# A change to a kernel

A Trainium2 kernel in raw Bass. Each change is traced through the code before it is run; then its result is given, and at the end why.

## The inputs

From the reference program:

~~~python
D_MODEL = 1024
BATCH = 1
SEQ = 512
DEPTH = 2
DEC_BATCH = 8
DEC_SEQ = 1
PAST_LEN = 4096
PAGE_SIZE = 128
MLA_HEADS = 8
Q_RANK = 384
KV_RANK = 256
NOPE_DIM = 64
ROPE_DIM = 32
V_DIM = 64
MLA_WIDTH = MLA_HEADS * V_DIM
ROPE_THETA = 10000.0
Q_BLOCK = 128
GMLP_GROUPS = 8
GMLP_CHUNK = 128
GMLP_WIDTH = 512
GMLP_GDIM = GMLP_WIDTH // GMLP_GROUPS
GLA_HEADS = 4
GLA_DK = 64
GLA_DV = 128
GLA_KW = GLA_HEADS * GLA_DK
GLA_VW = GLA_HEADS * GLA_DV
GLA_GATE_RANK = 16
GLA_TAU = 16.0
GLA_CHUNK = 64
N_BRANCH = 3
D_FF = ((8 * D_MODEL // 3 + 255) // 256) * 256
IN_SPLITS = (Q_RANK, KV_RANK, ROPE_DIM, GMLP_WIDTH, GMLP_WIDTH, GLA_KW, GLA_KW, GLA_VW,
             GLA_GATE_RANK, GLA_VW, N_BRANCH * D_MODEL)
D_IN = sum(IN_SPLITS)
kernel_name = 'hybrid_mla_gmlp_gla_decoder_step'
~~~

The reference program's inputs, by name, type and shape:

~~~text
x_prompt: float32 [1, 512, 1024]
x_sample: float32 [8, 1, 1024]
cache_ckv: float32 [2, 320, 128, 256]
cache_krope: float32 [2, 320, 128, 32]
state_gla: float32 [2, 8, 4, 64, 128]
page_table: int32 [8, 32]
g_mix: float32 [2, 1024]
w_in: float32 [2, 1024, 6320]
g_q: float32 [2, 384]
w_uq: float32 [2, 384, 8, 96]
g_kv: float32 [2, 256]
w_uk: float32 [2, 256, 8, 64]
w_uv: float32 [2, 256, 8, 64]
g_v: float32 [2, 512]
b_v: float32 [2, 512]
w_s: float32 [2, 8, 128, 128]
b_s: float32 [2, 8, 128]
w_a2: float32 [2, 16, 256]
b_a: float32 [2, 256]
g_gla: float32 [2, 128]
w_pa: float32 [2, 512, 1024]
w_pb: float32 [2, 512, 1024]
w_pc: float32 [2, 512, 1024]
w_o: float32 [2, 1024, 1024]
g_ffn: float32 [2, 1024]
w_gu: float32 [2, 1024, 5632]
w_down: float32 [2, 2816, 1024]
g_final: float32 [1024]
~~~

## The kernel

This version passes the check below. Parts that the changes do not touch are left out, as marked.

~~~python
import numpy as np
from contextlib import ExitStack
import concourse.bass as bass
from concourse import mybir
F32, F32R, BF16, I32 = mybir.dt.float32, mybir.dt.float32r, mybir.dt.bfloat16, mybir.dt.int32
ALU, ACT, AX = mybir.AluOpType, mybir.ActivationFunctionType, mybir.AxisListType
D, TP, TS, DEPTH, DEC = 1024, 512, 8, 2, 8
T, HT = TP + TS, (TP + TS) // 2
KD = D // 128
PAGE, NPG = 128, 32
H, QR, KVR, NOPE, ROPE = 8, 384, 256, 64, 32
GW, GH, GV = 512, 4, 128
DFF = 2816
KF = DFF // 128
C_Q, C_KV, C_KR, C_U, C_V = 0, 384, 640, 672, 1184
C_GQ, C_GK, C_GV, C_GA, C_GG, C_GATE = 1696, 1952, 2208, 2720, 2736, 3248
SC = float((NOPE + ROPE) ** -0.5)
NEG = -1e30
LEVELS = [16, 8, 4, 2, 1, 32, 64]
POFF = {3: 0, 0: 512, 2: 640, 1: 1024}
# ... lines 21 to 27 stand in the diff
KEY_STEP = {round(6.4 * b) - 1: b for b in range(1, 16)}
# ... lines 29 to 35 stand in the diff
VALUE_SLOT = [FIRST_SLOTS[u % 13] if u < 39 else 10 if u == 39 else LATER_SLOTS[(u - 40) % 11] for u in range(64)]
VALUE_HOLDER = [max((v for v in range(u) if VALUE_SLOT[v] == VALUE_SLOT[u]), default=None) for u in range(64)]
SLOT_LEFT = {9: "read K27", 10: "read K27", 8: "read K27", 4: "read K30", 5: "read K30", 6: "read K30", 7: "read K30",
             11: "read K31", 12: "read K31", 1: "read K31", 2: "read K31", 3: "read K31", 0: "read K31"}
PROMPT_FILLERS = {0: "v3", 1: "u0", 2: "u1", 3: "u2", 5: "u3"}
def constants():
    pos = np.concatenate([np.arange(TP), np.full(TS, NPG * PAGE)]).astype(np.float32)
    inv = np.power(np.float32(10000.0), -np.arange(16, dtype=np.float32) * np.float32(2.0) / np.float32(32.0)).astype(np.float32)
    ang = (pos[None, :] * inv[:, None]).astype(np.float32)
    cos, sin = np.cos(ang), np.sin(ang)
    cos2, sin2 = np.concatenate([cos, cos]), np.concatenate([-sin, sin])
    one = np.ones((64, T), np.float32)
    rot = np.concatenate([one, cos2, sin2, cos2, sin2, one, one[:32], cos2, sin2, one[:32]])
    rot = rot.reshape(3, 128, T).transpose(1, 0, 2).reshape(128, 3 * T)
    i = np.arange(128)
    ident = np.eye(128)
    neg = np.where(i[None, :] <= i[:, None], 0.0, NEG)
    tri = (i[:, None] <= i[None, :]).astype(np.float32)
    row, col = i[:, None] % 32, np.arange(32)[None, :]
    lev = [(row // L + 1 == col // L) & (col // L % 2 == 1) for L in LEVELS[:5]] + [row == col]
    lev = np.stack(lev, 1).reshape(128, -1)
    fold = np.zeros((128, 2, 4, ROPE))
    for d in range(32):
        for half in (0, 32):
            fold[64 + half + d, 0, :, d] = 1.0
            fold[half + d, 1, :, d] = 1.0
    row, col = i[:, None], i[None, :] % 32
    foldk = ((row == 32 + col) | (row == 64 + col)).astype(np.float32)
    new = np.full((128, 2, 8), NEG)
    for b in range(DEC):
        new[32 * (b % 4):32 * (b % 4) + 8, b // 4, b] = 0.0
    parts = {"rot": rot, "ident": ident, "neg": neg, "tri": tri, "lev": lev,
             "fold": fold.reshape(128, 256), "foldk": foldk, "new": new.reshape(128, 16)}
    return {"c_" + k: np.ascontiguousarray(v, np.float32) for k, v in parts.items()}
def gain_columns(v):
    names = ("g_mix", "g_q", "g_kv", "g_v", "b_v", "b_a", "g_gla", "g_ffn")
    per_layer = [v[n].reshape(DEPTH, -1, 128) for n in names]
    last = np.stack([v["g_final"].reshape(-1, 128)] * DEPTH)
    return np.ascontiguousarray(np.concatenate(per_layer + [last], axis=1).transpose(0, 2, 1))
def spatial_rows(v):
    bias = v["b_s"].reshape(DEPTH, 4, 2, 128).transpose(0, 2, 1, 3).reshape(DEPTH, 2, 512)
    first = v["w_s"][:, :, 0, 0].reshape(DEPTH, 4, 2).transpose(0, 2, 1)
    return np.ascontiguousarray(np.repeat(np.concatenate([bias, first], axis=2), 64, axis=1))
def host_slab(name, v, l):
    def rows(w, k0, nk, cols):
        return w[l][128 * k0:128 * (k0 + nk), cols].reshape(nk, 128, -1).transpose(1, 0, 2).reshape(128, -1)
# ... lines 82 to 125 left out
def laid_out(v):
# ... lines 127 to 134 left out
    pages = v["cache_ckv"].shape[1]
    latent = v["cache_ckv"].reshape(DEPTH, pages, PAGE // 4, 4, 2, 128).transpose(0, 1, 5, 4, 3, 2).reshape(DEPTH, pages, 128, 2 * PAGE)
    roped = v["cache_krope"].reshape(DEPTH, pages, PAGE // 4, 4, ROPE).transpose(0, 1, 3, 4, 2).reshape(DEPTH, pages, 128, PAGE // 4)
# ... lines 138 to 148 left out
class Signals:
# ... lines 150 to 160 left out
    def mark(self, key, event=None, by=1):
        sem = self.sem(key)
        self.count[key] += by
        self.last = (key, self.count[key])
        if event is not None:
            layer = -1 if event.split()[0] in ("raw", "whi", "wlo") else self.layer
            assert (layer, event) not in self.at, event
            self.at[layer, event] = self.last
        return sem, by
    def same(self, event, other):
        self.at[self.layer, event] = self.at[self.layer, other]
    def upto(self, event, layer=None):
        if not self.known:
            return self.sem("pages_loaded"), 16
        layer = self.layer if layer is None else layer
        key, value = self.known[layer, event] if (layer, event) in self.known else self.known[-1, event]
        return self.sem(key), value
# ... lines 178 to 180 left out
def plan():
# ... lines 182 to 233 left out
    for n, name in enumerate(KEY_FILLERS):
        lin(name)
        for k in range(8):
            if 8 * n + k in KEY_STEP:
                groups.extend(f"K{m}" for m, (first, _) in enumerate(KEY_BANKS) if first == KEY_STEP[8 * n + k])
# ... lines 239 to 256 left out
    for n, names in enumerate(between):
# ... lines 258 to 295 left out
def places(groups, narrow):
    at, before, held, turn = {}, {}, {}, 0
    first, used = {}, [-3, -3, -2, -2, -4, -4, -1, -1]
    for n, g in enumerate(groups):
        if prompt_banks(g):
            banks = prompt_banks(g)
        elif g[0] == "K" and g[1].isdigit():
# ... lines 303 to 324 left out
        before[g] = sorted({held[b] for b in banks if b in held}, key=groups.index)
# ... lines 326 to 344 left out
def trunk(nc, a, known):
    groups, slabs, narrow = plan()
    first_bank, before, ahead = places(groups, narrow)
    si = {n: i for i, (n, _) in enumerate(slabs)}
    NS = len(slabs)
    stack = ExitStack()
    with stack:
        S = Signals(nc, stack, known)
        mark, upto, own = S.mark, S.upto, S.own
        cursor = [(nc.sbuf_base + 31) // 32 * 32]
        top = [0]
        def sb(name, shape, dt=F32):
            size = int(np.prod(shape[1:])) * mybir.dt.size(dt)
            t = nc.alloc_sbuf_tensor_at(name, shape, dt, offset=cursor[0])
            cursor[0] += (size + 31) // 32 * 32
            top[0] = max(top[0], cursor[0])
            return t
        x_at = cursor[0]
        xT = sb("xT", [128, KD, T])
        hh, hl = sb("hh", [128, KD, T], F32R), sb("hl", [128, KD, T], F32R)
        raw_at = cursor[0]
        raw = [sb(f"raw{i}", [128, 1024]) for i in range(RAW_RING)]
        cursor[0] = raw_at
        wl = [sb(f"wl{i}", [128, 1024], F32R) for i in range(RAW_RING)]
        wh = [sb(f"wh{i}", [128, 1024], F32R) for i in range(W_RING)]
        sq_at = cursor[0]
        sq = [sb(f"sq{i}", [128, T]) for i in range(2)]
        yr = [sb(f"yr{i}", [128, T]) for i in range(2)]
        var_at = cursor[0]
        var, rs0, rs = sb("var", [128, T]), sb("rs0", [128, T]), sb("rs", [128, T])
        ones_at = cursor[0]
        ones, ident = sb("ones", [128, 128]), sb("ident", [128, 128])
        identb, negb = sb("identb", [128, 128], BF16), sb("negb", [128, 128], BF16)
        lev = sb("lev", [128, 6, 32])
        gn = sb("gn", [128, 40])
        one1 = sb("one1", [128, 1])
        ptab = sb("ptab", [1, DEC * NPG], I32)
        tri, newm = sb("tri", [128, 128]), sb("newm", [128, 2, DEC])
        ga = sb("ga", [17, T])
        fixed = cursor[0]
        vf, uf = xT[:, 0:4, :], xT[:, 4:8, :]
        brh, brl = {}, {}
        cursor[0] = x_at
        brh[1], brl[1] = sb("hbh", [128, 4, T], F32R), sb("hbl", [128, 4, T], F32R)
        cursor[0] = x_at
# ... lines 390 to 396 stand in the diff
        after_acc = cursor[0]
        cursor[0] = mix_at
        ckvf, krot = sb("ckvf", [128, 2, T]), sb("krot", [128, T])
        cqf = sb("cqf", [128, 3, T])
        cursor[0] -= 6240
        P0 = sb("P0", [128, 1280])
        cursor[0] += 6240 - 5120
        rot = sb("rot", [128, 2, T])
        assert cursor[0] <= after_acc
        cursor[0] = after_acc
        sample_at = after_acc + 4 * (288 + H * TS)
        smp_none = sb("smp_none", [8, 2, (sample_at - after_acc) // 4])
        smp = smp_none[:, 0, 0:288]
        cursor[0] = after_acc + 4 * 288
        qsf = sb("qsf", [128, H, TS])
        assert cursor[0] == sample_at
        rotk, foldk = sb("rotk", [128, T]), sb("foldk", [128, 128])
        krt = sb("krt", [128, T])
        cursor[0] = sample_at
        P1 = sb("P1", [128, 1280])
        fold = sb("fold", [128, 2, 128])
        cursor[0] += 6240 - 5120 - 1024
        queries_at = cursor[0]
        cqh, cql = sb("cqh", [128, 3, T], F32R), sb("cql", [128, 3, T], F32R)
        ckvh, ckvl = sb("ckvh", [128, 2, T], F32R), sb("ckvl", [128, 2, T], F32R)
        after_queries = cursor[0]
        cursor[0] += 8192 + 5120
        kxh = [sb(f"kxh{e}", [128, TP], F32R) for e in range(2)]
        kxl = [sb(f"kxl{e}", [128, TP], F32R) for e in range(2)]
        qxh = [sb(f"qxh{e}", [128, T], F32R) for e in range(2)]
        qxl = [sb(f"qxl{e}", [128, T], F32R) for e in range(2)]
        after_heads = cursor[0]
        vtp = sb("vtp", [128, 4, 512])
        PT = sb("PT", [128, 1280])
        mx = [sb(f"mx{i}", [128, 4]) for i in range(2)]
        nmx = [sb(f"nmx{i}", [128, 4]) for i in range(2)]
        rsum = [sb(f"rsum{i}", [128, 4]) for i in range(2)]
# ... lines 434 to 443 stand in the diff
        cursor[0] = tail_at
        wsT = sb("wsT", [128, 8, 128])
        bsb, w00 = sb("bsb", [128, 4, 128]), sb("w00", [128, 4])
        cursor[0] = tail_at
        gsig = [sb(f"gsig{i}", [128, T]) for i in range(2)]
        gtmp = sb("gtmp", [128, T])
        sn8, kn = sb("sn8", [128, 2, DEC]), sb("kn", [128, 3, DEC])
        cursor[0] = sample_at
        cursor[0] += 1024
        zz3 = sb("zz3", [128, TP])
        ATd = [sb("ATd0", [128, 2, 4, 32])]
        Oacc = sb("Oacc", [128, 2, KVR])
        assert cursor[0] <= queries_at
        cursor[0] = queries_at
# ... lines 458 to 464 stand in the diff
        after_ring = cursor[0]
        cursor[0] = queries_at
        vpg = [sb(f"vpg{i}", [128, 4, KVR]) for i in range(V_SLOTS)]
        after_values = cursor[0]
        pT = [sb("pT0", [128, 4, 128])]
        pTn = sb("pTn", [8, 2, 128])
        assert cursor[0] <= after_ring
        cursor[0] = mix_at + 4 * 2080
        vpg.extend(sb(f"vpg{i}", [128, 4, KVR]) for i in (9, 10))
        assert cursor[0] <= after_acc
        cursor[0] = after_ring
        scs = sb("scs", [128, 2, NPG * 32])
        gqb_at = cursor[0]
        pT.append(sb("pT1", [128, 4, 128]))
        ysm = sb("ysm", [128, 4, TS])
        sgs = [sb(f"sg{i}", [128, 2, T]) for i in range(2)]
        efs, ebl = sb("efs", [128, 2, TS]), sb("ebl", [128, 2, 4])
        mxs, lc = sb("mxs", [128, 2, 6]), sb("lc", [128, 2, 5])
        nms, rec = sb("nms", [128, 2]), sb("rec", [128, 2])
        wa2 = sb("wa2", [17, 256])
        zsm = sb("zsm", [128, 2, 2 * TS])
        by_row, turned_rows = sb("by_row", [128, 32]), sb("turned_rows", [128, 32])
        best, spread = sb("best", [128, 8]), sb("spread", [128, 4, 8])
        OT = sb("OT", [128, 2, 2, 4, 8])
        zz1 = sb("zz1", [128, TP])
        assert cursor[0] <= tail_at, (cursor[0], tail_at)
        cursor[0] = fixed
        gqs = [sb(f"gq{i}", [128, T]) for i in range(2)]
        gks = [sb(f"gk{i}", [128, T]) for i in range(2)]
        gvs = [sb(f"gv{i}", [128, 2, T]) for i in range(2)]
        assert cursor[0] <= mix_at
        cursor[0] = after_acc
        brh[2], brl[2] = sb("hch", [128, 4, T], F32R), sb("hcl", [128, 4, T], F32R)
        after_c = cursor[0]
        cursor[0] = sq_at
        ztok, stok = sb("ztok", [128, 4, 256]), sb("stok", [128, 4, 256])
        assert cursor[0] <= var_at
        cursor[0] = sq_at
        kvs = sb("kvs", [8, 3, 128])
        cursor[0] = var_at
        bts = [sb(f"bt{p}", [128, TP]) for p in range(2)]
        assert cursor[0] <= var_at + 4160
        cursor[0] = queries_at
        S0 = sb("S0", [128, DEC, 128])
        wuvf = sb("wuvf", [128, 2, 512])
        assert cursor[0] <= after_c
        cursor[0] = queries_at + 4096 * (V_SLOTS - 1)
        hr1_at = cursor[0]
        S1 = sb("S1", [128, DEC, 128])
        zz2_at = cursor[0]
        zz2 = sb("zz2", [128, TP])
        ATd.append(sb("ATd1", [128, 2, 4, 32]))
        assert cursor[0] <= after_ring
        cursor[0] = after_c
        Vts = [sb(f"Vt{p}", [128, 4, 2, 128]) for p in range(2)]
        cursor[0] += 2 * 4096
        kbts = [sb(f"kbt{p}", [128, 4, 128]) for p in range(2)]
        assert cursor[0] <= after_ring
        cursor[0] -= 2 * 4096 + 2 * 2048
        Ksel = sb("Ksel", [8, DEC, 128])
        cursor[0] -= 4096
        ATs = [sb(f"AT{p}", [128, 2, 4, 128]) for p in range(2)]
        cursor[0] = after_ring
        dds = [sb(f"dd{i}", [128, TP]) for i in range(3)]
        zzs = [sb("zz0", [128, TP]), zz1, zz2, zz3]
        assert cursor[0] <= gqb_at
        cursor[0] = zz2_at
        hv = [var, sb("hv1", [128, T])]
        assert cursor[0] <= after_ring
        cursor[0] = hr1_at
        hr = [rs0, sb("hr1", [128, T])]
        cursor[0] = after_c + 5 * 4096
        Salls = [sb("Sall0", [128, 5, 128])]
        assert cursor[0] <= hr1_at
        cursor[0] = after_ring
        Salls.append(sb("Sall1", [128, 5, 128]))
        cursor[0] = gqb_at
        gqb = sb("gqb", [128, 2, DEC, 2])
        cursor[0] = mix_at
        mh = sb("mh", [128, KD, T], F32R)
        cursor[0] = after_c
        ml = sb("ml", [128, KD, T], F32R)
        cursor[0] = fixed
        fh, fl = sb("fh", [128, KF, T], F32R), sb("fl", [128, KF, T], F32R)
        fsig = [sb(f"fsig{i}", [128, T]) for i in range(2)]
        assert top[0] == slot_at[4], (top[0], tail_at)
        kpg, key_pair = {}, {}
        for x, y in KEY_PAIRS:
            step = slot_at[y] - slot_at[x]
            cursor[0] = slot_at[y] + slot_bytes - 2 * step
            both = sb(f"kp{x}{y}", [128, 2, step // 4])[:, :, step // 4 - 8 * KCOL:step // 4].rearrange("p s (b q c) -> p s b q c", b=4, q=2)
            key_pair[x, y] = both
            kpg[x], kpg[y] = both[:, 0, :, :, :], both[:, 1, :, :, :]
        cursor[0] = slot_at[4]
        vpg.extend(sb(f"vpg{i}", [128, 4, KVR]) for i in (11, 12))
        assert top[0] <= nc.sbuf_usable_end, (top[0], nc.sbuf_usable_end)
        PS = stack.enter_context(nc.psum_tensor("PS", [128, 8, 512], F32))
        def bank(g, b=0):
            return PS[:, first_bank[g] + b, :]
        def pair(g, n=HT):
            s = first_bank[g]
            return PS[:, s:s + 2, 0:n]
        def halves(ap):
            return ap.rearrange("p (a b) -> p a b", a=2)
        def rows(w, l, k0, nk, c0, m):
            return w[bass.ds(l, 1), k0 * 128:(k0 + nk) * 128, c0:c0 + m].rearrange("a (k p) m -> p (a k) m", p=128)
        slab_at = np.concatenate([[0], np.cumsum([slab_columns(n) for n, _ in slabs])]).tolist()
        def slab(name, hi):
            nk = nk_of(name)
            i, n = S.layer * NS + si[name], slab_columns(name)
            return (wh[i % W_RING][:, 0:n] if hi else wl[i % RAW_RING][:, 0:n]).rearrange("p (k m) -> p k m", k=nk)
        def wait_slab_used(eng, who, i):
            l, i = i // NS, i % NS
            name, last = slabs[i]
# ... lines 579 to 595 stand in the diff
            n = slab_columns(slabs[i][0])
            act.dma_start(raw[g % RAW_RING][:, 0:n], a["wpack"][bass.ds(l, 1), :, slab_at[i]:slab_at[i] + n].rearrange("a p m -> p (a m)")).then_inc(*mark(f"raw_loaded{g % RAW_RING}", f"raw {g}", 16))
            S.last = last
        pool_pages = a["cache_keys"].shape[1]
        def page_numbers(engine, w, half=None):
            at = 8 * w + 4 * (half or 0)
            return nc.values_load_multi_w_load_instructions(
                ptab[0:1, at:at + (8 if half is None else 4)], engines=[engine], min_val=0, max_val=pool_pages - 1,
                skip_runtime_bounds_check_because="the table was clamped to the pool on the chip")[1]
        def number_of(bj, q):
            return 4 * (bj // 2) + 2 * q + bj % 2
        def latent_query(kk, b, j):
            return qlz[:, kk, 24 + 32 * b - 8 * j:56 + 32 * b - 8 * j]
        block = stack.enter_context(nc.Block())
        @block.vector
        def _(dve):
            S.last = None
            S.enter(-1)
            split = [0]
            def weights(i):
                while split[0] <= min(max(S.layer, 0) * NS + i + AHEAD, DEPTH * NS - 1):
                    k = split[0]
                    n = slab_columns(slabs[k % NS][0])
                    s = k % RAW_RING
                    dve.wait_ge(*upto(f"whi {k}"))
                    dve.tensor_tensor(wl[s][:, 0:n], raw[s][:, 0:n], wh[k % W_RING][:, 0:n].bitcast(F32), ALU.subtract).then_inc(*mark("w_low_ready", f"wlo {k}"))
                    split[0] += 1
            def lo(name, pieces):
                dve.wait_ge(*upto(f"hi {name}"))
                for n, (dst, src, high) in enumerate(pieces):
                    ins = dve.tensor_tensor(dst, src, high.bitcast(F32), ALU.subtract)
                    if n == len(pieces) - 1:
                        ins.then_inc(*mark("low_ready", f"lo {name}"))
            def variance(c, width, eps):
                dve.wait_ge(*upto(f"pe {c}"))
                dve.wait_ge(*own())
                dve.tensor_scalar(halves(var[:, :]), pair(c), 1.0 / width, eps, ALU.mult, ALU.add).then_inc(*mark("var_ready", f"free {c}"))
            def rsqrt(c, width, eps, out):
                variance(c, width, eps)
                root(c, out)
            def root(c, out):
                dve.wait_ge(*upto(f"rs0 {c}"))
                dve.wait_ge(*own())
                dve.scalar_tensor_tensor(var[:, :], var[:, :], -0.5, rs0[:, :], ALU.mult, ALU.mult).then_inc(*mark("dve_step"))
                dve.wait_ge(*own())
# ... lines 641 to 648 left out
            def normed(n, src, gain, dh, dl, prefix, place=None):
                pend = []
                for k in range(n):
# ... lines 652 to 658 left out
                    if len(pend) == 2:
                        kk, yy = pend.pop(0)
                        lo(f"{prefix}{kk}", [(dl[:, kk, :], yy, dh[:, kk, :])])
                for kk, yy in pend:
                    lo(f"{prefix}{kk}", [(dl[:, kk, :], yy, dh[:, kk, :])])
# ... lines 664 to 692 left out
            dve.tensor_scalar(ptab[:, :], ptab[:, :], 0, pool_pages - 1, ALU.max, ALU.min).then_inc(*mark("setup_step", "pages clamped"))
# ... lines 694 to 697 left out
            for l in range(DEPTH):
                S.enter(l)
# ... lines 700 to 722 left out
                S.same("free kf", "krot")
# ... lines 724 to 758 left out
                def keys(j):
# ... lines 760 to 773 left out
                def normalise(h):
# ... lines 775 to 779 left out
                    for n, i in enumerate((0, 1, 2, 3)):
# ... lines 781 to 804 left out
                def latent_queries():
# ... lines 806 to 808 left out
                    for kk in range(2):
                        at = qlz[:, kk, 24:QROW].rearrange("p (b c) -> p b c", b=DEC)
                        dve.tensor_copy(at[:, :, 0:8].rearrange("p b (m e) -> p b m e", e=2),
                                        PS[:, s:s + 2, 32 * kk:32 * kk + 32].rearrange("p e (m b) -> p b m e", m=4))
                    for j in range(4):
                        for e in range(2):
                            r = slice(32 * j, 32 * j + 32)
# ... lines 816 to 821 left out
                keys(0)
# ... lines 823 to 837 left out
                for h in range(4):
# ... lines 839 to 850 left out
                    if h % 2 == 0:
                        keys((h + 2) // 2)
# ... lines 853 to 863 left out
                keys(3)
# ... lines 865 to 892 left out
                def key_maximum(n):
                    dve.wait_ge(*upto(f"free K{n}"))
                    i0, i1 = KEY_BANKS[n]
                    dve.tensor_reduce(mxs[:, :, n], scs[:, :, 64 * i0:64 * i1], AX.X, ALU.max).then_inc(*mark("dve_evac", f"max K{n}"))
# ... lines 897 to 926 left out
                for n, name in enumerate(KEY_FILLERS):
# ... lines 928 to 936 left out
                    else:
                        p, e = int(name[2]), int(name[-1])
                        if name == "gv00":
                            dve.wait_ge(*upto("read K1"))
# ... lines 941 to 948 left out
                    if n == 1:
                        dve.wait_ge(*upto("out ckv"))
                        dve.wait_ge(*upto("out kr"))
                        for k, g in enumerate(("vt01", "vt23")):
# ... lines 953 to 1012 left out
                for c in range(8):
                    if c:
                        gate(1, c)
                    if c % 2 == 0 and c < 6:
                        n = c // 2 + 1
                        if n >= 2:
                            dve.wait_ge(*upto(f"read V{16 * n - 17}"))
# ... lines 1020 to 1037 left out
                    if c == 7:
                        dve.wait_ge(*upto("read V47"))
# ... lines 1040 to 1053 left out
                def spread_queries():
# ... lines 1055 to 1057 left out
                    for p in range(2):
                        for e in range(2):
                            r = slice(64 * e, 64 * e + 64)
                            ins = dve.tensor_copy(gqb[r, p, :, e], gqs[p][r, TP:T])
                    ins.then_inc(*mark("value_ready", "gqb"))
                def sample_output():
                    dve.wait_ge(*upto("pe oh"))
                    src = bank("oh")[:, 0:64].rearrange("p (m e b) -> p e m b", e=2, b=8)
                    for e in range(2):
                        r = slice(64 * e, 64 * e + 64)
# ... lines 1068 to 1265 left out
            for b in range(2):
                c = slice(HT * b, HT * b + HT)
# ... lines 1268 to 1282 left out
        def _(act):
            S.last = None
            S.enter(-1)
# ... lines 1286 to 1290 left out
            def weights(i, more=True):
                while split[0] <= min(max(S.layer, 0) * NS + i + AHEAD, DEPTH * NS - 1):
# ... lines 1293 to 1308 left out
            def hi(name, pieces, after):
                for e in after:
                    act.wait_ge(*upto(e))
                for n, (dst, src) in enumerate(pieces):
# ... lines 1313 to 1343 left out
            for l in range(DEPTH):
                S.enter(l)
# ... lines 1346 to 1372 left out
                for i, g in enumerate(("v01", "v23")):
# ... lines 1374 to 1380 left out
                def exps(h):
# ... lines 1382 to 1385 left out
                    for n, i in enumerate((3, 0, 2, 1)):
# ... lines 1387 to 1398 left out
                def output(h):
                    r = slice(64 * (h % 2), 64 * (h % 2) + 64)
                    act.wait_ge(*upto(f"pe o{h}"))
                    blocks = oa[r, h // 2, :].rearrange("p (i t) -> p i t", i=4)
                    act.activation(blocks[:, 1:3, :], bank(f"o{h}")[64:128, :].rearrange("p (i t) -> p i t", i=4)[:, 1:3, :], ACT.Copy)
                    act.activation(blocks[:, 0::3, :], bank(f"o{h}")[0:64, :].rearrange("p (i t) -> p i t", i=4)[:, 0::3, :], ACT.Copy).then_inc(*mark("act_evac", f"free o{h}"))
# ... lines 1405 to 1466 left out
                S.same("act uf", "free u3")
                rs_guess("bv")
                output(7)
                def key_scores(n):
                    act.wait_ge(*upto(f"pe K{n}"))
                    i0, i1 = KEY_BANKS[n]
                    act.activation(scs[:, :, 64 * i0:64 * i1], bank(f"K{n}")[:, 0:128 * (i1 - i0)].rearrange("p (g c) -> p g c", g=2), ACT.Copy).then_inc(*mark("act_evac", f"free K{n}"))
# ... lines 1474 to 1482 left out
                for n, name in enumerate(KEY_FILLERS):
# ... lines 1484 to 1702 left out
            for b in range(2):
                c = slice(HT * b, HT * b + HT)
# ... lines 1705 to 1709 left out
        def _(pe):
            S.last = None
            S.enter(-1)
            done_groups = [0]
            def begin(g):
                assert groups[done_groups[0]] == g, (g, groups[done_groups[0]])
                for held in before[g]:
                    pe.wait_ge(*upto(last_read(held)))
                if S.layer:
                    for held in ahead[g]:
                        pe.wait_ge(*upto(last_read(held), S.layer - 1))
# ... lines 1721 to 1725 left out
            def linear(g, parts, xh, xl, c0=0, full=T, ready=None, within={}):
# ... lines 1727 to 1729 left out
                for n in parts:
                    pe.wait_ge(*upto(f"wlo {S.layer * NS + si[n]}"))
                    for k in range(nk_of(n)):
                        if ready:
                            pe.wait_ge(*upto(f"{ready}{k0}", S.layer - (ready == "lo h")))
                        w = [slab(n, True)[:, k, c0:c0 + 128], slab(n, False)[:, k, c0:c0 + 128]]
                        if full == T:
                            for b in range(2):
                                c = slice(HT * b, HT * b + HT)
# ... lines 1739 to 1744 left out
                    if n != parts[-1]:
                        ins.then_inc(*mark("slab_read", f"read {n}"))
                ins.then_inc(*mark("group_ready", f"pe {g}"))
            nsq = [0]
            def add_square(g, first, last):
# ... lines 1750 to 1754 left out
                if last:
                    ins.then_inc(*mark("group_ready", f"pe {g}"))
                    S.same(f"sq used {i}", f"pe {g}")
# ... lines 1758 to 1774 left out
            for l in range(DEPTH):
                S.enter(l)
# ... lines 1777 to 1803 left out
                for i, g in enumerate(("v01", "v23")):
# ... lines 1805 to 1809 left out
                    for b in range(2):
                        c = slice(128 * (2 * i + b), 128 * (2 * i + b) + 128)
# ... lines 1812 to 1825 left out
                def scores(h):
# ... lines 1827 to 1833 left out
                    for i, g, b, c in ((3, "a", 0, 0), (0, "a", 1, 0), (2, "a", 1, 128), (1, "b", 0, 0)):
                        out = bank(f"s{h}{g}", b)
                        qc, w = slice(128 * i, 128 * i + 128), 128 * (i + 1)
# ... lines 1837 to 1857 left out
                def pv(h):
# ... lines 1859 to 1861 left out
                    m = slice(64 * h, 64 * h + 64)
# ... lines 1863 to 1874 left out
                def latent_queries():
# ... lines 1876 to 1878 left out
                    for m in range(4):
                        for kk in range(2):
                            for e in range(2):
                                r = slice(64 * e, 64 * e + 64)
                                out = bank("ql", e)[:, 32 * kk + 8 * m:32 * kk + 8 * m + 8]
                                ins = pe.matmul(out, wukT[r, m, kk, :], qsf[r, 2 * m + e, :], start=True, stop=True)
                        for e in range(2):
                            r = slice(64 - 64 * e, 128 - 64 * e)
# ... lines 1887 to 1889 left out
                def new_scores():
# ... lines 1891 to 1893 left out
                    for g in range(2):
                        for kk in range(3):
                            for bj in range(4):
                                b = 4 * g + bj
                                q = latent_query(kk, b, 0) if kk < 2 else qrz[:, b, :, :].rearrange("p j h -> p (j h)")
                                ins = pe.matmul(bank("Sn")[32 * bj:32 * bj + 32, 8 * g:8 * g + 8], q, kn[:, kk, :], start=kk == 0, stop=kk == 2)
# ... lines 1900 to 1915 left out
                        scores(h + 1)
                    if h == 4:
                        key(3)
                    if h:
                        pv(h - 1)
                    if h == 7:
                        begin("bv")
                        pe.wait_ge(*upto("bv squares"))
                        for b in range(2):
                            ins = pe.matmul(bank("bv", b)[:, 0:HT], ones[:, :], sq[0][:, HT * b:HT * b + HT], start=True, stop=True)
                        ins.then_inc(*mark("group_ready", "pe bv"))
                    turn_probs(h, "a")
                    if h == 6:
                        turn_probs(6, "b")
                        latent_queries()
                        continue
                    if h in PROMPT_FILLERS:
                        branch_b(PROMPT_FILLERS[h])
                    if h == 0 or h == 2:
                        key((h + 2) // 2)
                    if h == 4:
                        query(7)
                    if h == 7:
                        new_scores()
                    if h == 0 or h == 2:
                        query(h + 3)
                    turn_probs(h, "b")
                    if h == 1 or h == 3:
                        query(h + 3)
                    if h == 1:
                        begin("bm")
                        pe.wait_ge(*upto("v summed"))
                        for b in range(2):
                            ins = pe.matmul(bank("bm", b)[:, 0:HT], ones[:, :], sq[0][:, HT * b:HT * b + HT], start=True, stop=True)
                        ins.then_inc(*mark("group_ready", "pe bm"))
                def keys(b):
                    c, g = b // 2, b % 2
                    units = (4 * c + g, 4 * c + 2 + g)
                    n = next(k for k, (_, last) in enumerate(KEY_BANKS) if b < last)
                    first, last = KEY_BANKS[n]
                    if b == first:
                        begin(f"K{n}")
                    at = 64 * (last - first) * g + 128 * ((b - first) // 2)
                    out = bank(f"K{n}")[:, at:at + 128].rearrange("p (t i q) -> p i q t", i=2, q=2)
                    blocks = [(kk, j) for kk in range(2) for j in range(4)] + [(2, 0)]
# ... lines 1961 to 1993 stand in the diff
                    for g in range(2):
                        for h in range(2):
                            a = 2 * g + h
                            ins = turn(bank(f"pt{n}n")[:, 128 * a:128 * a + 128], scs[:, g, 256 * n + 128 * h:256 * n + 128 * h + 128])
                    ins.then_inc(*mark("group_ready", f"pe pt{n}n"))
                def values(c, g):
                    pe.wait_ge(*upto(f"free pt{c // 2}n"))
                    first = 8 * c + 4 * g
                    for u in range(first, first + 4):
                        pe.wait_ge(*upto(f"values {u}"))
                    for j in range(4):
                        for bj in range(4):
                            u = first + bj
                            ins = pe.matmul(bank("O")[32 * bj:32 * bj + 8, 256 * g:256 * g + 256],
                                            pT[c // 2 % 2][:, 2 * g + c % 2, 32 * bj + 8 * j:32 * bj + 8 * j + 8],
                                            vpg[VALUE_SLOT[u]][:, j, :], start=False, stop=(c, g, j) == (7, 1, 3))
                            if j == 3 and u < 63:
                                ins.then_inc(*mark("values_read", f"read V{u}"))
                    if first == 60:
                        ins.then_inc(*mark("group_ready", "pe O"))
                def turn_values():
                    for k, g in enumerate(("vt01", "vt23")):
                        begin(g)
                        if k == 0:
                            pe.wait_ge(*upto("vn"))
                        for b in range(2):
                            for i in range(4):
                                c = 128 * (2 * k + b)
                                ins = turn(bank(g, b)[:, 128 * i:128 * i + 128], vf[:, i, c:c + 128])
                        ins.then_inc(*mark("group_ready", f"pe {g}"))
                def mix_tokens():
                    pe.wait_ge(*upto("wsT"))
                    pe.wait_ge(*upto("free vt23"))
                    for i in range(4):
                        begin(f"mx{i}")
                        for e in range(2):
                            r = slice(64 * e, 64 * e + 64)
                            for c in range(4):
                                ins = pe.matmul(bank(f"mx{i}")[r, 128 * c:128 * c + 128],
                                                vtok[:, c, 128 * i + 64 * e:128 * i + 64 * e + 64], wsT[:, 2 * i + e, :],
                                                start=True, stop=True)
                        ins.then_inc(*mark("group_ready", f"pe mx{i}"))
                keys(0)
                pv(7)
                for n, name in enumerate(KEY_FILLERS):
                    begin(name)
                    pe.wait_ge(*upto(f"wlo {l * NS + si[name]}"))
                    for k in range(8):
                        for b in range(2):
                            c = slice(HT * b, HT * b + HT)
# ... lines 2044 to 2047 left out
                        if 8 * n + k in KEY_STEP:
                            keys(KEY_STEP[8 * n + k])
# ... lines 2050 to 2065 left out
                for k in range(8):
# ... lines 2067 to 2072 left out
                    for b in range(2):
                        c = slice(HT * b, HT * b + HT)
# ... lines 2075 to 2079 left out
                for bj in range(4):
                    r = slice(32 * bj, 32 * bj + 32)
                    pe.matmul(bank("O")[r, :].rearrange("p (g r) -> p g r", g=2), pTn[:, 0, r], smp_none[:, :, 0:256], start=True, stop=False)
                for bj in range(4):
                    r = slice(32 * bj, 32 * bj + 32)
# ... lines 2085 to 2119 left out
                def level(i):
# ... lines 2121 to 2124 left out
                    for c in range(4):
                        for h in range(0, 128, max(32, 2 * L)):
                            for e in range(2):
                                r, t = slice(64 * e, 64 * e + 64), 128 * c + h
# ... lines 2129 to 2139 left out
                def sample_update(p):
                    begin(f"Us{p}")
                    pe.wait_ge(*upto(f"Ksel {p}"))
                    for q in range(8):
                        for e in range(2):
                            r = slice(64 * e, 64 * e + 64)
# ... lines 2146 to 2155 left out
                def outputs(p):
# ... lines 2157 to 2160 left out
                    for e in range(2):
                        for c in range(4):
                            t = slice(128 * c, 128 * c + 128)
                            pe.matmul(bank(f"oc{p}", e)[:, t], Vts[p][:, c, e, :], ATs[p][:, e, c, :], start=c == 0, stop=False)
                    for c in range(1, 4):
                        for e in range(2):
                            r, t = slice(64 * e, 64 * e + 64), slice(128 * c, 128 * c + 128)
# ... lines 2168 to 2176 left out
                for p in range(2):
                    begin(f"D{p}")
                    for c in range(4):
                        for h in range(0, 128, 32):
                            for e in range(2):
                                r, t = slice(64 * e, 64 * e + 64), slice(128 * c + h, 128 * c + h + 32)
# ... lines 2183 to 2219 left out
                for p in range(2):
# ... lines 2221 to 2223 left out
                    for e in range(2):
                        r = slice(64 * e, 64 * e + 64)
# ... lines 2226 to 2260 left out
            for b in range(2):
                c = slice(HT * b, HT * b + HT)
# ... lines 2263 to 2282 left out
        def _(sp):
            S.last = None
            S.enter(-1)
            S.enter(0)
            sp.dma_start(gn[:, :], a["gains"][0:1, :, :].rearrange("a p c -> p (a c)")).then_inc(*mark("x_loaded0", "ld gains", 16))
            S.enter(-1)
# ... lines 2289 to 2296 left out
            for l in range(DEPTH):
                S.enter(l)
# ... lines 2299 to 2328 left out
                sp.wait_ge(*upto("pages clamped"))
                for i in range(16):
# ... lines 2331 to 2344 left out
                    if KEY_HOLDER[w] is not None:
                        sp.wait_ge(*upto(f"read K{KEY_HOLDER[w]}"))
                    for q in range(2):
                        for bj in range(4):
                            sp.dma_start(key_page(w, bj, q),
                                         a["cache_keys"][bass.ds(l, 1), bass.ds(numbers[number_of(bj, q)], 1), :, :].rearrange("a n p c -> p (a n c)")).then_inc(
                                *mark(f"keys_loaded{KEY_SLOT[w]}", f"keys {w}" if q and bj == 3 else None, 16))
# ... lines 2352 to 2354 left out
                for c in range(8):
                    for g in range(2):
                        numbers = [page_numbers(mybir.EngineType.SP, 4 * c + 2 * i + g, 0) for i in range(2)]
                        for bj in range(2):
                            u = 8 * c + 4 * g + bj
                            sp.wait_ge(*upto(SLOT_LEFT[VALUE_SLOT[u]] if VALUE_HOLDER[u] is None else f"read V{VALUE_HOLDER[u]}"))
# ... lines 2361 to 2364 left out
                sp.wait_ge(*upto(f"read V{max(u for u in range(64) if VALUE_SLOT[u] == 1)}"))
# ... lines 2366 to 2368 left out
                sp.wait_ge(*upto(f"read V{max(u for u in range(64) if VALUE_SLOT[u] == 0)}"))
# ... lines 2370 to 2384 left out
            for b in range(2):
                c = slice(HT * b, HT * b + HT)
# ... lines 2387 to 2389 left out
            sp.wait_ge(S.sem("y_stored"), 128)
        @block.gpsimd
        def _(pool):
            S.enter(-1)
            pool.wait_ge(*upto("pages clamped"))
            for l in range(DEPTH):
                S.enter(l)
                S.last = None
# ... lines 2398 to 2409 left out
                pool.dma_start(key_page(1, 3, 1),
                               a["cache_keys"][bass.ds(l, 1), bass.ds(numbers[7], 1), :, :].rearrange("a n p c -> p (a n c)")).then_inc(
                    *mark("keys_too_loaded3", "keys 1", 16))
                pool.wait_ge(*upto("lo q7"))
                pool.wait_ge(*upto("pe pt6b"))
                for w in range(3, 32, 2):
                    numbers = page_numbers(mybir.EngineType.Pool, w)
                    if KEY_HOLDER[w] is not None:
                        pool.wait_ge(*upto(f"read K{KEY_HOLDER[w]}"))
                    for q in range(2):
                        for bj in range(4):
                            pool.dma_start(key_page(w, bj, q),
                                           a["cache_keys"][bass.ds(l, 1), bass.ds(numbers[number_of(bj, q)], 1), :, :].rearrange("a n p c -> p (a n c)")).then_inc(
                                *mark(f"keys_too_loaded{KEY_SLOT[w]}", f"keys {w}" if q and bj == 3 else None, 16))
                for c in range(8):
                    for g in range(2):
                        numbers = [page_numbers(mybir.EngineType.Pool, 4 * c + 2 * i + g, 1) for i in range(2)]
                        for bj in range(2, 4):
                            u = 8 * c + 4 * g + bj
                            pool.wait_ge(*upto(SLOT_LEFT[VALUE_SLOT[u]] if VALUE_HOLDER[u] is None else f"read V{VALUE_HOLDER[u]}"))
# ... lines 2430 to 2438 left out
    return S.at
# ... lines 2440 to 2474 left out
~~~

## The check

Each version is built for the chip and then run in the instruction-level simulator with its race detector on. The run must end, and the outputs must be finite and agree with the reference within bounds. A version can fail by a data race, a semaphore race, a deadlock, NaN or inf, wrong values, a read of memory that it has not written, or a refusal by the build. The simulator fills memory that was never written with NaN and refuses most reads of bytes that still belong to an earlier tile.

## Change 1, to the kernel above

~~~diff
--- before.py
+++ after.py
@@ -21,7 +21,7 @@
 TOFF = {0: 0, 1: 512, 3: 896, 2: 1024}
 G_MIX, G_Q, G_KV, G_V, B_V, B_A, G_GLA, G_FFN, G_FIN = 0, 8, 11, 13, 17, 21, 23, 24, 32
 RAW_RING, W_RING, AHEAD = 5, 3, 2
-K_SLOTS, V_SLOTS, KY_AFTER_TAIL = 3, 9, 6400
+V_SLOTS, KY_AFTER_TAIL = 9, 6400
 QROW = 24 + 32 * DEC
 KCOL = 2 * PAGE + PAGE * ROPE // 128
 KEY_FILLERS = ("gg00", "gg01", "gq0", "gk0", "gv00", "gv01", "gq1", "gk1", "gv10", "gv11", "gg10", "gg11")
@@ -29,7 +29,7 @@
 KEY_BANKS = ((0, 2), (2, 6), (6, 10), (10, 14), (14, 16))
 KEYS_DONE = {next(s // 8 for s, b in KEY_STEP.items() if b == last - 1): k for k, (_, last) in enumerate(KEY_BANKS)}
 KEY_SLOT = [0, 3, 4, 6, 1, 0, 2, 4] + [6, 1, 5, 2, 0, 6, 4, 5, 1, 0, 2, 4, 6, 1, 5, 2, 0, 6, 4, 5, 1, 0, 2, 4]
-KEY_PAIRS = ((1, 2), (0, 4), (6, 5))
+KEY_PAIRS = ((1, 2), (0, 4), (6, 5), (3, 6))
 KEY_ORDER = [4 * (b // 2) + b % 2 + 2 * i for b in range(16) for i in range(2)]
 KEY_HOLDER = [max((v for v in KEY_ORDER[:KEY_ORDER.index(w)] if KEY_SLOT[v] == KEY_SLOT[w]), key=KEY_ORDER.index, default=None) for w in range(32)]
 FIRST_SLOTS, LATER_SLOTS = (9, 10, 8, 4, 5, 6, 7, 11, 12, 1, 2, 3, 0), (8, 4, 5, 6, 7, 11, 12, 1, 2, 3, 0)
@@ -390,7 +390,7 @@
         brh[0], brl[0] = sb("hah", [128, 4, T], F32R), sb("hal", [128, 4, T], F32R)
         cursor[0] = fixed
         oa = sb("oa", [128, 4, TP])
-        kx_most = sb("kx_most", [128, 7, KCOL])
+        first_slot_at = cursor[0]
         mix_at = fixed + 16640
         cursor[0] = mix_at
         macc = sb("macc", [128, KD, T])
@@ -434,10 +434,10 @@
         rrec = [sb(f"rrec{i}", [128, 4]) for i in range(2)]
         P = [P0, P1]
         tail_at = cursor[0]
-        cursor[0] = mix_at
+        cursor[0] = first_slot_at + 4 * 8 * KCOL
+        assert mix_at <= cursor[0] <= mix_at + 1152
+        cursor[0] = mix_at + 1152
         wukT = sb("wukT", [128, 4, 2, 128])
-        cursor[0] = mix_at + 4160
-        kx_last = sb("kx_last", [128, 1, KCOL])
         cursor[0] = fixed + 8192
         vtok = sb("vtok", [128, 4, 512])
         assert cursor[0] <= mix_at
@@ -458,7 +458,7 @@
         qlz, qrz = sb("qlz", [128, 2, QROW]), sb("qrz", [128, DEC, 4, 8])
         ring_at = cursor[0]
         slot_bytes = 4 * 8 * KCOL
-        slot_at = {0: ring_at, 1: ring_at + slot_bytes, 2: ring_at + 2 * slot_bytes, 5: ring_at + 3 * slot_bytes,
+        slot_at = {3: first_slot_at, 0: ring_at, 1: ring_at + slot_bytes, 2: ring_at + 2 * slot_bytes, 5: ring_at + 3 * slot_bytes,
                    4: tail_at + KY_AFTER_TAIL, 6: after_acc - 128 - slot_bytes}
         assert slot_at[1] <= queries_at + 2 * 6240 and slot_at[5] <= after_heads
         cursor[0] = slot_at[5] + slot_bytes
@@ -579,17 +579,7 @@
             is_last = i + 1 >= NS or slabs[i + 1][1] != last
             eng.wait_ge(*upto(f"pe {last}" if is_last else f"read {name}", l))
         def key_page(w, bj, q):
-            s = KEY_SLOT[w]
-            if s != K_SLOTS:
-                return kpg[s][:, bj, q, :]
-            return kx_most[:, 2 * bj + q, :] if 2 * bj + q < 7 else kx_last[:, 0, :]
-        def key_pages(w, bj):
-            s = KEY_SLOT[w]
-            if s != K_SLOTS:
-                return [(slice(0, 2), kpg[s][:, bj, :, :])]
-            if bj < 3:
-                return [(slice(0, 2), kx_most[:, 2 * bj:2 * bj + 2, :])]
-            return [(slice(0, 1), kx_most[:, 6:7, :]), (slice(1, 2), kx_last[:, :, :])]
+            return kpg[KEY_SLOT[w]][:, bj, q, :]
         def load_slab(act, g):
             last = S.last
             l, i = g // NS, g % NS
@@ -1961,33 +1951,19 @@
                     def stationary(kk, j, bj):
                         return latent_query(kk, 4 * g + bj, j) if kk < 2 else qrz[:, 4 * g + bj, :, :].rearrange("p j h -> p (j h)")
                     slots = tuple(KEY_SLOT[w] for w in units)
-                    if slots in KEY_PAIRS:
-                        for w in units:
-                            pe.wait_ge(*upto(f"keys {w}"))
-                        for kk, j in blocks:
-                            x = slice(PAGE * kk + 32 * j, PAGE * kk + 32 * j + 32)
-                            for bj in range(4):
-                                ins = pe.matmul(out[32 * bj:32 * bj + 32, :, :, :], stationary(kk, j, bj), key_pair[slots][:, :, bj, :, x],
-                                                start=(kk, j) == (0, 0), stop=kk == 2)
-                    else:
-                        for i, w in enumerate(units):
-                            pe.wait_ge(*upto(f"keys {w}"))
-                            for part in range(2 if KEY_SLOT[w] == K_SLOTS else 1):
-                                for kk, j in blocks:
-                                    x = slice(PAGE * kk + 32 * j, PAGE * kk + 32 * j + 32)
-                                    for bj in range(4):
-                                        for q, pages in key_pages(w, bj)[part:part + 1]:
-                                            ins = pe.matmul(out[32 * bj:32 * bj + 32, i, q, :], stationary(kk, j, bj), pages[:, :, x],
-                                                            start=(kk, j) == (0, 0), stop=kk == 2)
-                            if i == 0:
-                                ins.then_inc(*mark("keys_read", f"read K{w}"))
+                    for w in units:
+                        pe.wait_ge(*upto(f"keys {w}"))
+                    for kk, j in blocks:
+                        x = slice(PAGE * kk + 32 * j, PAGE * kk + 32 * j + 32)
+                        for bj in range(4):
+                            ins = pe.matmul(out[32 * bj:32 * bj + 32, :, :, :], stationary(kk, j, bj), key_pair[slots][:, :, bj, :, x],
+                                            start=(kk, j) == (0, 0), stop=kk == 2)
                     if b < last - 1:
                         ins.then_inc(*mark("keys_read", f"read K{units[1]}"))
                     else:
                         ins.then_inc(*mark("group_ready", f"pe K{n}"))
                         S.same(f"read K{units[1]}", f"pe K{n}")
-                    if slots in KEY_PAIRS:
-                        S.same(f"read K{units[0]}", f"read K{units[1]}")
+                    S.same(f"read K{units[0]}", f"read K{units[1]}")
                 def turn_scores(n):
                     begin(f"pt{n}n")
                     pe.wait_ge(*upto(f"exps {n}"))
~~~

### Trace

1. The hunks, in the diff's order.
 - `K_SLOTS` is dropped from the constants.
 - `KEY_PAIRS` gains `(3, 6)`.
 - `kx_most` at `fixed + 8192` becomes a bare address, `first_slot_at`.
 - `wukT` moves from `mix_at` to `mix_at + 1152`. `kx_last` at `mix_at + 4160` disappears, and an assert bounds the slot's end.
 - `slot_at` gains key 3.
 - `key_page` always uses `kpg`, and `key_pages` goes.
 - `keys(b)` loses its unpaired branch. "read K{units[0]}" is always an alias of "read K{units[1]}". This touches semaphore `keys_read` and bank group K0.

2. Sizes. `KCOL` = 256 + 32 = 288, so a page takes 1152 bytes and a slot 9216. `oa` takes 8192 bytes, so `first_slot_at` = fixed + 8192. The slot ends at fixed + 17408, and `mix_at` = fixed + 16640, so the end is mix_at + 768. The assert `mix_at <= cursor[0] <= mix_at + 1152` holds. `wukT` takes 4096 bytes and covers mix_at + 1152 to mix_at + 5248.

3. Does the paired view of 3 and 6 land on the right bytes? `macc` takes 16640 bytes, so `slot_at[6]` = mix_at + 16640 - 128 - 9216 = mix_at + 7296 = fixed + 23936. The step is 15744 bytes, or 3936 words, which exceeds the 2304 words of a slot. The cursor becomes fixed + 23936 + 9216 - 31488 = fixed + 1664, a multiple of 32 past `fixed`. Row 0's tail starts at fixed + 1664 + 15744 - 9216 = fixed + 8192, which is slot 3. Row 1's tail starts at fixed + 23936, which is slot 6. The tensor ends at fixed + 33152, where slot 6 ends, so nothing grows. The assert on `top[0] == slot_at[4]` stands before the loop and sees no new term: neither the bare address nor the moved `wukT` passes the old top.

4. Is `kpg[6]` consistent? The loop sets it from pair (6, 5), then again from (3, 6). DMAs to slot 6 now write through `kp36`, while the later (6, 5) matmuls read through `kp65`. By the formula slot x starts at `slot_at[x]` and slot y at `slot_at[y]`, so both views name fixed + 23936 with the same (b, q, c) order. The bytes are physical SBUF, and `keys {w}` orders each write before its read. The two names do no harm.

5. Is every pair of slots in the dictionary, now that the fallback is gone? b=0: units (0, 2), slots (0, 4). b=1: (1, 3), slots (3, 6). b=2: (4, 6), (1, 2). b=3: (5, 7), (0, 4). b=4: (8, 10), (6, 5). b=5: (9, 11), (1, 2). b=6: (12, 14), (0, 4). b=7: (13, 15), (6, 5). b=8: (16, 18), (1, 2). b=9: (17, 19), (0, 4). b=10: (20, 22), (6, 5). b=11: (21, 23), (1, 2). b=12: (24, 26), (0, 4). b=13: (25, 27), (6, 5). b=14: (28, 30), (1, 2). b=15: (29, 31), (0, 4). All are keys of `key_pair`; only b=1 took the removed branch.

6. The new matmul at b=1. The moving operand is `key_pair[3, 6][:, :, bj, :, x]`, with free dims 2 (step 3936), 2 (step 288) and 32 (step 1). The output is `out[32*bj:..., :, :, :]`, dims i, q, t = 2, 2, 32, so 128 columns in one bank. Unit i pairs with row s, so unit 1 goes to slot 3 and unit 3 to slot 6, the order of the old writes. The stationary operand depends on g and bj only, so both units share it.
 The PSUM page of the Trainium skill says `first_mm` clears the bits of the whole bank in the quadrants written. Here (kk, j) = (0, 0) issues one start per quadrant over all 128 columns. Eight matmuls then accumulate: seven more for kk < 2, and kk = 2. Columns of b=0 were complete by then. For g=1 the offset is 64*2 + 0 = 128, disjoint from b=0's columns 0 to 127. Values agree.

7. Signals. K0's range is (0, 2), so b=1 is `last - 1`: the last matmul marks "pe K0", "read K3" aliases it, then "read K1" aliases "read K3". For b=0, "read K2" is marked and "read K0" aliases it. No event is registered twice. The lost increment on `keys_read` shifts later counts, but `mark` recomputes them and waits take them from the table.

8. Can waiting for keys 1 and 3 together deadlock? "keys 3" is loaded by the Pool queue after "lo q7" and "pe pt6b". `KEY_HOLDER[3]` is None, since w=3 is the first in slot 6, so it needs no "read K1". The vector engine waits for "read K1" at `gv00`, filler 4, while `KEY_STEP` puts keys(1) at step round(6.4) - 1 = 5, inside filler 0. Nothing on that path waits backwards. Old code also needed keys 3 in the same call.

9. Later writers of slot 3's bytes. Only w=1 uses slot 3. `vtok` covers fixed + 8192 to 16384, `gvs` fixed + 8320 to 16640, and `gks[1]` ends at fixed + 8320. `gv00` on the vector engine waits for "read K1", now the later "pe K0", so it is stronger. `gk1` is filler 7, after keys(1) on TensorE, whose matmuls complete in program order by the Trainium skill's TensorE page. `vtok` is filled from vt01 and vt23; its evacuation lines are left out, but the overlap with pages 0 to 6 is old. The slot's new tail, mix_at to +768, is later `macc`, whose writers follow the branch outputs.

10. Earlier owners of the moved bytes. Page (3, 1) is at offset 7*1152 = 8064: fixed + 16256 to 17408, that is mix_at - 384 to mix_at + 768. Pages 0 to 6 end below `mix_at`, so their early load sees no new neighbour. Page 7 used to lie over `krot` (mix_at + 4160 to 5312); it now lies over the head of `ckvf`. `wukT` used to lie wholly in `ckvf` (4160 bytes); it now also lies over `krot`'s first 1088 bytes. Could page 7 land before `ckvf` is read out, or `wukT` before `krot` is? Page 7 keeps its own late `dma_start` on Pool, after left-out lines 2398 to 2409. The `wukT` load and its waits are left out too. The printed `S.same("free kf", "krot")` shows only that `krot` is produced on the vector engine before the attention heads. `wukT` is first needed at h == 6. The printed lines show no early load, so no fault is established, but the exchange of owners is the exposed point.

11. Does the new slot overlap `wukT` itself? 768 < 1152, so there are 384 bytes between them. Slot 6 starts at mix_at + 7296, beyond wukT's end at 5248. `P0` at mix_at + 6240 is beyond it too.

12. Weighing. Geometry, pairing, accumulation, aliasing of events and progress all close. The riskiest accesses are the loads of page 7 of keys 1 over `ckvf` and of `wukT` over `krot`. Their waits are in lines left out, and a data race is the likeliest failure if one of them covers only its old owner. No printed line shows that, so the forecast is that the version passes.

Verdict before the run: it passes the check (chance of passing: 68 in 100).

### Result

The version read memory that it had not written, or went out of bounds.

~~~text
RuntimeError: Attempt to read data for sbuf tensor kp65_212 (id: 169) accessed memory that's potentially conflicting with
  - kp36_213 (line 358, 
~~~

## Trying a fix

The message says that a read through `kp65` met bytes that still belong to `kp36`; it is cut after "line 358,". Adding `(3, 6)` to `KEY_PAIRS` puts slot 6 in two tensors. The loop sets `kpg[6]` from `(6, 5)`, then replaces it from `(3, 6)`, and `key_page` sends every slot 6 load through `kp36`. At b=4, units 8 and 10 have slots (6, 5): unit 8 is written through `kp36` and read through `key_pair[6, 5]`, which is `kp65`. Step 4 saw the two names and wrongly called them harmless. A repair can write each unit through the pair that reads it. Reordering `KEY_PAIRS` would only move the refusal to unit 3 at b=1. No other slot stands in two pairs.

~~~diff
--- before.py
+++ after.py
@@ -580,5 +580,6 @@
             eng.wait_ge(*upto(f"pe {last}" if is_last else f"read {name}", l))
         def key_page(w, bj, q):
-            return kpg[KEY_SLOT[w]][:, bj, q, :]
+            first = w - w % 4 + w % 2
+            return key_pair[KEY_SLOT[first], KEY_SLOT[first + 2]][:, w // 2 % 2, bj, q, :]
         def load_slab(act, g):
             last = S.last
~~~

For w=1 and 3 `first` is 1, giving `kp36` rows 0 and 1; for w=8 and 10 it is 8, giving `kp65`. Every load then names the tensor its matmuls read, at the same addresses, so no wait, count or space total changes. Step 5 shows that all slot pairs are keys. The remaining risk is a left-out load order around `wukT` and page 7, which the first refusal may have hidden. Passing is likely. Chance of passing: 77 in 100.

The patched version passed the check.

The pass bears out the cause: once each load names the tensor that its matmuls read, the simulator no longer refuses. Addresses and waits are unchanged, so the program does the same as before and the patch only satisfies the check; the patched version was not run on a chip. Nothing of the change is given up. `kpg` stays filled, with `kpg[6]` still a view of `kp36`; no printed line uses it now, and it could be removed if no left-out line does.

## Why change 1 failed

The check's text says that the simulator refuses most reads of bytes that still belong to an earlier tile; here that tile is `kp36`, and equal addresses do not lift the refusal. Before the change each paired slot stood in one pair only, so its writer and reader shared a name. Both views put slot 6 at `slot_at[6]`; by that arithmetic, and with the `keys {w}` waits, only the checker objects; a chip was not run.

The trace in hindsight. Step 4 went wrong. It stated the fact that mattered, that the loads write under one name and the later matmuls read under another, and then closed with "The two names do no harm". It took equal addresses and a semaphore wait as enough, where the check also tests ownership by tensor. The printed `KEY_PAIRS`, the `kpg` assignment and step 5's pair for b=4 were enough to foresee the refusal.

Step 12 carried this over into a false forecast of a pass, and named the loads of `wukT` and page 7 as the riskiest accesses. The patched version keeps both placements, and the simulator, with its race detector on, accepted them. Step 9 gives the slot's new part as `mix_at` to +768 only: page 7 begins at fixed + 16256, so it also newly covers the last 128 bytes of `vtok`, an overlap that the patched version keeps too.

One phrase in step 6 is also false: the stationary operand does not depend on `g` and `bj` only, since `stationary(kk, j, bj)` also takes `kk` and `j`. It does not depend on the unit, so both units still share it. The sizes in steps 2 and 3 and the pair table in step 5 hold.

To carry over. When a slot joins a second overlapping tensor view, follow each load and its matching read to the tensor name as well as the address: a per-slot table keeps only the last view assigned, and this simulator refuses most reads through the other view of bytes last written through that one.
